# A change to a kernel

A Trainium2 kernel in raw Bass. Each change is traced through the code before it is run; then its result is given, and at the end why.

## The inputs

From the reference program:

~~~python
D_MODEL = 1024
BATCH = 1
SEQ = 512
DEPTH = 2
HEAD_DIM = 64
BLOCK = 128
SWA_HEADS = D_MODEL // (2 * HEAD_DIM)
SWA_KV_HEADS = SWA_HEADS // 4
SWA_GROUP = SWA_HEADS // SWA_KV_HEADS
WINDOW = 128
RWKV_HEADS = D_MODEL // (2 * HEAD_DIM)
RWKV_DIM = RWKV_HEADS * HEAD_DIM
DECAY_LORA = 64
ICLR_LORA = 64
GATE_LORA = 128
FOX_HEADS = D_MODEL // HEAD_DIM
FOX_DIM = FOX_HEADS * HEAD_DIM
D_FF = 2816
PLE_DIM = 256
N_EVEN = (DEPTH + 1) // 2
N_ODD = DEPTH // 2
NORM_EPS = 1e-6
GN_EPS = 64e-5
L2_EPS = 1e-12
SWA_Q = SWA_HEADS * HEAD_DIM
SWA_KV = SWA_KV_HEADS * HEAD_DIM
SWA_COLS = SWA_Q + 2 * SWA_KV
RWKV_COLS = 3 * RWKV_DIM + DECAY_LORA + ICLR_LORA + GATE_LORA
RWKV_SPLITS = [RWKV_DIM, 2 * RWKV_DIM, 3 * RWKV_DIM,
               3 * RWKV_DIM + DECAY_LORA, 3 * RWKV_DIM + DECAY_LORA + ICLR_LORA]
EVEN_IN = SWA_COLS + RWKV_COLS
EVEN_OUT = SWA_Q + RWKV_DIM
FOX_IN = 3 * FOX_DIM + FOX_HEADS
kernel_name = "hybrid_swa_rwkv7_fox_macaron"
~~~

The reference program's inputs, by name, type and shape:

~~~text
x: float32 [1, 512, 1024]
p: float32 [2, 1, 512, 256]
ffn1_norm: float32 [2, 1024]
ffn1_w_gu: float32 [2, 1024, 5632]
ffn1_w_down: float32 [2, 2816, 1024]
mix_norm: float32 [2, 1024]
ffn2_norm: float32 [2, 1024]
ffn2_w_gu: float32 [2, 1024, 5632]
ffn2_w_down: float32 [2, 2816, 1024]
ple_norm: float32 [2, 1024]
ple_w_gate: float32 [2, 1024, 1024]
ple_w_proj: float32 [2, 256, 1024]
even_w_in: float32 [1, 1024, 2560]
even_w_out: float32 [1, 1024, 1024]
swa_sinks: float32 [1, 8]
rwkv_mu: float32 [1, 1792]
rwkv_w0: float32 [1, 512]
rwkv_w2: float32 [1, 64, 512]
rwkv_a0: float32 [1, 512]
rwkv_a2: float32 [1, 64, 512]
rwkv_g2: float32 [1, 128, 512]
rwkv_k_k: float32 [1, 512]
rwkv_k_a: float32 [1, 512]
rwkv_r_k: float32 [1, 8, 64]
rwkv_ln_w: float32 [1, 512]
rwkv_ln_b: float32 [1, 512]
fox_w_in: float32 [1, 1024, 3088]
fox_b_f: float32 [1, 16]
fox_w_out: float32 [1, 1024, 1024]
final_norm: float32 [1024]
~~~

## The kernel

This version passes the check below. Parts that the changes do not touch are left out, as marked.

~~~python
import math
from contextlib import ExitStack
import concourse.bass as bass
from concourse import mybir
F32 = mybir.dt.float32
F32R = mybir.dt.float32r
ALU = mybir.AluOpType
ACT = mybir.ActivationFunctionType
AX = mybir.AxisListType
P = 128
T = 512
DM = 1024
DT = DM // P
# ... lines 14 to 16 left out
PLE = 256
FOX_HEADS = 16
# ... lines 19 to 27 left out
NB = T // P
MASKED = 1e30
PT = PLE // P
HD = 64
# ... lines 32 to 60 left out
class Jobs:
    FIRST = 2
    def __init__(self):
        self.tiles = []
        self.phases = {}
    def phase(self, name, tiles):
        self.phases[name] = (len(self.tiles) + self.FIRST, len(tiles))
        self.tiles += tiles
    def of(self, n):
        n -= self.FIRST
        return self.tiles[n] if n < len(self.tiles) else 0
def trunk(nc, dram, out, stages=STAGES):
    ctx = ExitStack()
    with ctx:
        def sb(name, shape, dt=F32, stack=ctx):
            return stack.enter_context(nc.sbuf_tensor(name, shape, dt))
        def sem(name):
            return ctx.enter_context(nc.semaphore(name))
        jobs = Jobs()
        norms = {}
        stage_base = {}
        for st in stages:
            stage_base[st] = len(jobs.tiles) + jobs.FIRST
            norms[st] = len(norms)
# ... lines 85 to 89 left out
            elif st.startswith("ple"):
                jobs.phase(st, [DT + PT] * DT)
# ... lines 92 to 97 left out
        norms["final"] = len(norms)
        mixers = {st: k for k, st in enumerate(s for s in stages if s[:3] in ("fox", "eve"))}
# ... lines 100 to 102 left out
        for st in stages:
# ... lines 104 to 106 left out
        ple_index = {st: k for k, st in enumerate(s for s in stages if s.startswith("ple"))}
        gain_of = {"ffn1": "ffn1_norm", "ffn2": "ffn2_norm", "ple": "ple_norm", "even": "mix_norm",
                   "fox": "mix_norm"}
        vectors = [dram[gain_of[st[:-2]]][int(st[-1])] for st in stages] + [dram["final_norm"]]
        rwkv = {}
        if "even_0" in stages:
            for name in ("mu", "w0", "a0", "k_k", "k_a", "r_k", "ln_w", "ln_b"):
                v = dram["rwkv_" + name][0]
                rwkv[name] = sum(u.shape[0] for u in vectors) // P
                vectors.append(v.rearrange("h d -> (h d)") if name == "r_k" else v)
        VECS = sum(v.shape[0] for v in vectors) // P
        x = sb("x", [P, DT, T])
        vec_rows = sb("vec_rows", [VECS, P])
        vecs = sb("vecs", [P, VECS])
        gains = vecs[:, 0:len(norms) * DT].rearrange("p (n d) -> p n d", d=DT)
# ... lines 122 to 127 stand in the diff
        def view(name, shape, dt=F32):
            with ExitStack() as s:
                if offset[0]:
                    s.enter_context(nc.sbuf_tensor("ahead_of_" + name, [P, offset[0] // 4], F32))
                t = s.enter_context(nc.sbuf_tensor(name, shape, dt))
            offset[0] += -(-4 * math.prod(shape[1:]) // 32) * 32
# ... lines 134 to 136 left out
        act_in, act_out, other, prod, sq, sq_sum, rms, rinv = [
            view(name, [P, T]) for name in "act_in act_out other prod sq sq_sum rms rinv".split()]
        at(W)
        w_raw = [view(f"w_raw{s}", [P, 2 * DT, P]) for s in range(2)]
        w_hi = [view(f"w_hi{s}", [P, 2 * DT, P], F32R) for s in range(2)]
        w_lo = [view(f"w_lo{s}", [P, 2 * DT, P], F32R) for s in range(2)]
# ... lines 143 to 150 left out
        emb_hi = view("emb_hi", [P, PT, T], F32R)
        emb_lo = view("emb_lo", [P, PT, T], F32R)
# ... lines 153 to 156 left out
        rows_in = view("rows_in", [P, T // P, DM])
        rows_out = view("rows_out", [P, T // P, DM])
        scaled = view("scaled", [P, DT, T])
# ... lines 160 to 230 left out
        tmp = [[act_in, act_out, other, prod, sq, sq_sum, rms, rinv], []]
# ... lines 232 to 239 left out
            we.append(view(f"we{q}", [P, 2, NC, C]))
        cum_dram = nc.dram_tensor("cum_dram", [FOX_HEADS, T], F32, kind="Internal").ap()
        bank = [ctx.enter_context(nc.psum_tensor(f"bank{b}", [P, T], F32)) for b in range(8)]
        consts_ready = sem("consts_ready")
        rows_loaded = [sem(f"rows_loaded{b}") for b in range(T // P)]
# ... lines 245 to 250 stand in the diff
        job_done = sem("job_done")
        banks_free = sem("banks_free")
        x_ready = sem("x_ready")
        xn_hi_ready = sem("xn_hi_ready")
        xn_ready = sem("xn_ready")
        sq_ready = sem("sq_ready")
        sq_sum_ready = sem("sq_sum_ready")
        ms_ready = sem("ms_ready")
        rms_ready = sem("rms_ready")
# ... lines 260 to 265 left out
        xt_ready = sem("xt_ready")
        scaled_ready = sem("scaled_ready")
        ot_ready = sem("ot_ready")
        ot_by_vector = sem("ot_by_vector")
        ot_by_scalar = sem("ot_by_scalar")
# ... lines 271 to 274 left out
        emb_ready = sem("emb_ready")
# ... lines 276 to 306 left out
        def each_job(e, name, step, peel_first=False):
            base, count = jobs.phases[name]
            lead = 2 if peel_first else 0
            for j in range(lead):
                step(base + j, j, (base + j) % 2, jobs.of(base + j + 2))
            if count - 2 > lead:
                with e.Fori(0, (count - 2 - lead) // 2) as i:
                    for s in range(2):
                        step(i * 2 + (base + lead + s), i * 2 + (lead + s), (base + lead + s) % 2,
                             jobs.of(base + lead + s + 2))
            for j in range(count - 2, count):
                step(base + j, j, (base + j) % 2, jobs.of(base + j + 2))
        def loads_due(n, slot):
            return 32 * (n // 2) if isinstance(n, int) else n * 16 - 16 * slot
        def load_tiles(e, n, slot, first, tiles, src):
            e.dma_start(w_raw[slot][:, first:first + tiles], src).then_inc(w_loaded[slot], 16)
        def split_hi(act, n, slot, tiles):
            if tiles:
                act.wait_ge(w_loaded[slot], loads_due(n, slot))
                nc.scalar.copy(w_hi[slot][:, 0:tiles], w_raw[slot][:, 0:tiles]).then_inc(w_hi_ready, 1)
        def split_lo(dve, n, slot, tiles):
            if tiles:
                dve.wait_ge(w_hi_ready, n + 1)
                nc.vector.tensor_tensor(w_lo[slot][:, 0:tiles], w_raw[slot][:, 0:tiles],
                                        w_hi[slot][:, 0:tiles].bitcast(F32),
                                        ALU.subtract).then_inc(w_ready, 1)
        def product(dst, slot, first, tiles, hi, lo, before=None):
            for k in range(tiles):
                if before is not None:
                    before(k)
                w = (w_hi[slot][:, first + k], w_lo[slot][:, first + k])
                nc.tensor.matmul(dst, w[0], hi[:, k], start=k == 0, stop=False)
                nc.tensor.matmul(dst, w[1], hi[:, k], start=False, stop=False)
                last = nc.tensor.matmul(dst, w[0], lo[:, k], start=False, stop=k == tiles - 1)
            return last
        def gain_hi(act, norm, d):
            if norm == norms["final"]:
                act.wait_ge(x_ready, d + (DT * norm + 1))
# ... lines 345 to 351 stand in the diff
            if norm == norms["final"]:
                return
            dve.wait_ge(xn_hi_ready, d + (DT * norm + 1))
            nc.vector.scalar_tensor_tensor(xn_lo[:, ds(d)], x[:, ds(d)], gains[:, norm, ds(d)],
                                           xn_hi[:, ds(d)].bitcast(F32), ALU.mult,
                                           ALU.subtract).then_inc(xn_ready, 1)
        def square_sum(pool, norm):
            pool.wait_ge(x_ready, DT * norm + 1)
# ... lines 360 to 370 stand in the diff
            if norm:
                pe.wait_ge(rms_ready, norm)
            nc.tensor.matmul(bank[4][:], ones[:], sq_sum[:], start=True, stop=True).then_inc(ms_ready, 1)
        def root(act, norm):
            act.wait_ge(ms_ready, norm + 1)
            if norm:
                act.wait_ge(rinv_ready, norm)
            nc.scalar.activation(rms[:], bank[4][:], ACT.Sqrt, bias=eps_col[:],
                                 scale=1.0 / DM).then_inc(rms_ready, 1)
        def inverse(dve, norm):
            dve.wait_ge(rms_ready, norm + 1)
            nc.vector.reciprocal(rinv[:], rms[:]).then_inc(rinv_ready, 1)
        def ffn_load(e, st, w_gu, w_down):
            gu = w_gu.rearrange("(k p) f -> p k f", p=P)
            f0 = 0
            for half, tiles in enumerate(HALVES):
                def up(n, j, slot, _):
                    e.wait_ge(w_ready, n - 1)
# ... lines 389 to 391 left out
                each_job(e, f"{st}up{half}", up)
                down_rows = w_down[f0 * P:(f0 + tiles) * P].rearrange("(k p) f -> p k f", p=P)
                def down(n, j, slot, _):
                    e.wait_ge(w_ready, n - 1)
                    for k in (0, tiles // 2):
                        load_tiles(e, n, slot, k, tiles // 2,
                                   down_rows[:, k:k + tiles // 2, ds(j * P, P)])
                each_job(e, f"{st}down{half}", down)
                f0 += tiles
        def ffn_tensor(pe, st):
            norm = norms[st]
            h0 = h_base[st]
# ... lines 404 to 415 stand in the diff
                    first = isinstance(j, int) and j == 0
                    pe.wait_ge(w_ready, n + 1)
                    pe.wait_ge(banks_free, n - 1)
                    product(bank[2 * slot][:], slot, 0, tiles, h_hi, h_lo,
                            (lambda k: pe.wait_ge(h_ready, h0 + k + 1)) if first else None
                            ).then_inc(job_done, 1)
                each_job(pe, f"{st}down{half}", down, peel_first=True)
                h0 += tiles
# ... lines 424 to 429 stand in the diff
                    act.wait_ge(job_done, n + 1)
                    split_hi(act, n + 2, slot, ahead)
                    act.wait_ge(act_in_ready, j + (g0 + 1))
                    nc.scalar.activation(act_out[:], act_in[:], ACT.Silu).then_inc(act_out_ready, 1)
                    act.wait_ge(prod_ready, j + (h0 + 1))
                    nc.scalar.copy(h_hi[:, ds(j)], prod[:]).then_inc(h_hi_ready, 1)
                each_job(act, f"{st}up{half}", up)
                g0 += tiles
                h0 += tiles
                def down(n, j, slot, ahead):
                    if half:
                        gain_hi(act, norm + 1, j)
                    act.wait_ge(job_done, n + 1)
                    split_hi(act, n + 2, slot, ahead)
                each_job(act, f"{st}down{half}", down)
# ... lines 445 to 450 stand in the diff
                def up(n, j, slot, ahead):
                    dve.wait_ge(job_done, n + 1)
                    nc.vector.tensor_tensor(act_in[:], bank[2 * slot][:], rinv[:],
                                            ALU.mult).then_inc(act_in_ready, 1)
                    nc.vector.tensor_tensor(other[:], bank[2 * slot + 1][:], rinv[:],
                                            ALU.mult).then_inc(banks_free, 1)
                    split_lo(dve, n + 2, slot, ahead)
                    dve.wait_ge(act_out_ready, j + (g0 + 1))
                    dve.wait_ge(banks_free, n + 1)
# ... lines 460 to 462 left out
                    nc.vector.tensor_tensor(h_lo[:, ds(j)], prod[:], h_hi[:, ds(j)].bitcast(F32),
                                            ALU.subtract).then_inc(h_ready, 1)
                each_job(dve, f"{st}up{half}", up)
                g0 += tiles
                h0 += tiles
                def down(n, j, slot, ahead):
                    dve.wait_ge(job_done, n + 1)
                    step = nc.vector.scalar_tensor_tensor(x[:, ds(j)], bank[2 * slot][:], 0.5,
                                                          x[:, ds(j)], ALU.mult, ALU.add)
                    if half:
                        step.then_inc(x_ready, 1)
                        dve.wait_ge(x_ready, j + (DT * (norm + 1) + 1))
                        dve.sem_inc(banks_free, 1)
                        gain_lo(dve, norm + 1, j)
                    else:
                        step.then_inc(banks_free, 1)
                    split_lo(dve, n + 2, slot, ahead)
                each_job(dve, f"{st}down{half}", down)
        def ple_load_rows(e, st, p):
            e.wait_ge(job_done, stage_base[stages[norms[st] - 1]])
            e.dma_start(emb_rows[:], p.rearrange("(b p) c -> p b c", p=P)).then_inc(emb_loaded, 16)
        def ple_load(e, st, w_gate, w_proj):
            gate = w_gate.rearrange("(k p) c -> p k c", p=P)
            proj = w_proj.rearrange("(k p) c -> p k c", p=P)
            def job(n, j, slot, _):
                e.wait_ge(w_ready, n - 1)
                load_tiles(e, n, slot, 0, DT, gate[:, :, ds(j * P, P)])
                load_tiles(e, n, slot, DT, PT, proj[:, :, ds(j * P, P)])
            each_job(e, st, job)
        def ple_tensor(pe, st):
            norm, m = norms[st], ple_index[st]
            def job(n, j, slot, _):
                first = isinstance(j, int) and j == 0
                pe.wait_ge(w_ready, n + 1)
                pe.wait_ge(banks_free, n - 1)
                product(bank[2 * slot][:], slot, 0, DT, xn_hi, xn_lo,
                        (lambda k: pe.wait_ge(xn_ready, DT * norm + k + 1)) if first else None)
                if first:
                    mean_square(pe, norm)
                    pe.wait_ge(emb_loaded, 16 * (m + 1))
                    for k in range(PT):
                        for b in range(T // P):
                            last = nc.tensor.transpose(bank[5 + k][:, b * P:(b + 1) * P],
                                                       emb_rows[:, b, k * P:(k + 1) * P], ident[:])
                        last.then_inc(emb_t_ready, 1)
                    pe.wait_ge(emb_ready, PT * (m + 1))
                product(bank[2 * slot + 1][:], slot, DT, PT, emb_hi, emb_lo).then_inc(job_done, 1)
            each_job(pe, st, job, peel_first=True)
        def ple_scalar(act, st):
            norm, m = norms[st], ple_index[st]
            for k in range(PT):
                act.wait_ge(emb_t_ready, PT * m + k + 1)
                nc.scalar.copy(emb_hi[:, k], bank[5 + k][:]).then_inc(emb_hi_ready, 1)
            root(act, norm)
            def job(n, j, slot, ahead):
                act.wait_ge(job_done, n + 1)
                split_hi(act, n + 2, slot, ahead)
                act.wait_ge(act_in_ready, j + (gated_base[st] + 1))
                nc.scalar.activation(act_out[:], act_in[:], ACT.Sigmoid).then_inc(act_out_ready, 1)
                if norm + 1 == norms["final"]:
                    gain_hi(act, norm + 1, j)
            each_job(act, st, job)
            if norm + 1 < norms["final"]:
                with act.Fori(0, DT) as d:
                    gain_hi(act, norm + 1, d)
        def ple_vector(dve, st):
            norm, m = norms[st], ple_index[st]
            for k in range(PT):
                dve.wait_ge(emb_hi_ready, PT * m + k + 1)
                nc.vector.tensor_tensor(emb_lo[:, k], bank[5 + k][:], emb_hi[:, k].bitcast(F32),
                                        ALU.subtract).then_inc(emb_ready, 1)
            inverse(dve, norm)
            dve.wait_ge(rinv_ready, norm + 1)
            def job(n, j, slot, ahead):
                dve.wait_ge(job_done, n + 1)
                nc.vector.tensor_tensor(act_in[:], bank[2 * slot][:], rinv[:],
                                        ALU.mult).then_inc(act_in_ready, 1)
                split_lo(dve, n + 2, slot, ahead)
                dve.wait_ge(act_out_ready, j + (gated_base[st] + 1))
                nc.vector.tensor_tensor(prod[:], act_out[:], bank[2 * slot + 1][:],
                                        ALU.mult).then_inc(banks_free, 1)
                dve.wait_ge(banks_free, n + 1)
                nc.vector.tensor_tensor(x[:, ds(j)], x[:, ds(j)], prod[:], ALU.add).then_inc(x_ready, 1)
            each_job(dve, st, job)
            if norm + 1 < norms["final"]:
                with dve.Fori(0, DT) as d:
                    gain_lo(dve, norm + 1, d)
        def out_load(e, st, w_out):
            rows = w_out.rearrange("(k p) c -> p k c", p=P)
            def job(n, j, slot, _):
                e.wait_ge(w_ready, n - 1)
# ... lines 554 to 556 left out
        def out_tensor(pe, st):
            y0 = DT * mixers[st]
            def job(n, j, slot, _):
                first = isinstance(j, int) and j == 0
                pe.wait_ge(w_ready, n + 1)
                pe.wait_ge(banks_free, n - 1)
                product(bank[2 * slot][:], slot, 0, DT, y_hi, y_lo,
                        (lambda k: pe.wait_ge(y_ready, y0 + k + 1)) if first else None
                        ).then_inc(job_done, 1)
            each_job(pe, st + "out", job, peel_first=True)
        def out_scalar(act, st):
            def job(n, j, slot, ahead):
                gain_hi(act, norms[st] + 1, j)
                act.wait_ge(job_done, n + 1)
                split_hi(act, n + 2, slot, ahead)
            each_job(act, st + "out", job)
        def out_vector(dve, st):
            norm = norms[st] + 1
            def job(n, j, slot, ahead):
                dve.wait_ge(job_done, n + 1)
                nc.vector.tensor_tensor(x[:, ds(j)], bank[2 * slot][:], x[:, ds(j)],
                                        ALU.add).then_inc(x_ready, 1)
                dve.wait_ge(x_ready, j + (DT * norm + 1))
                dve.sem_inc(banks_free, 1)
# ... lines 581 to 589 left out
        def even_load(e, st, w_in):
# ... lines 591 to 593 left out
            for j, pair in enumerate(pairs):
                e.wait_ge(w_ready, base + j - 1)
                for part, col in enumerate(pair):
                    load_tiles(e, base + j, (base + j) % 2, part * DT, DT, cols[:, :, col:col + P])
            for m in range(2):
                n = base + 2 + m
                e.wait_ge(w_ready, n - 1)
                for part in range(2):
                    load_tiles(e, n, n % 2, part * DT, DT, cols[:, :, (2 * m + part) * P:][:, :, 0:P])
            with e.Fori(0, 3 * RP // 4) as i:
                for j in range(2):
                    n = i * 2 + (base + 4 + j)
                    e.wait_ge(w_ready, n - 1)
# ... lines 607 to 609 left out
        def even_tensor(pe, st):
            norm = norms[st]
            base = jobs.phases[st + "in"][0]
            def groups(first, last):
                for g in range(first, last):
                    n = base + g // (2 * DT)
                    slot, k, t = n % 2, g % DT, g % (2 * DT)
                    if t == 0:
                        pe.wait_ge(w_ready, n + 1)
                        pe.wait_ge(banks_free, n - 1)
# ... lines 620 to 628 left out
            def logits(a, u):
                if u == 0:
                    pe.wait_ge(banks_free, base + 2 + a // 2 + 1)
# ... lines 632 to 694 left out
        def even_scalar(act, st):
# ... lines 696 to 701 left out
            def exponents(a):
                for h in range(2):
# ... lines 704 to 706 left out
                    for n in range(NB):
                        nc.scalar.activation(swa_p[:, h, n], swa_logit[:, h, n], ACT.Exp,
                                             bias=swa_nm[:, h, n:n + 1], accum_out=swa_sum[:, h, n:n + 1])
                    nc.scalar.activation(swa_esink[:, h], swa_nm[:, h], ACT.Exp,
                                         bias=swa_sink[:, 2 * a + h:2 * a + h + 1]
# ... lines 712 to 718 left out
            def values_hi(a):
                act.wait_ge(E["swa_o_done"], a + 1)
                nc.scalar.copy(y_hi[:, a], bank[6][:]).then_inc(y_hi_ready, 1)
# ... lines 722 to 741 left out
        def even_vector(dve, st):
# ... lines 743 to 756 left out
            dve.sem_inc(banks_free, 1)
# ... lines 758 to 761 left out
            nc.vector.tensor_tensor(lora_in[:, 1, 1:T + 1], bank[2 * slot + 1][:], rinv[:],
                                    ALU.mult).then_inc(banks_free, 1)
            split_lo(dve, base + 3, slot, jobs.of(base + 3))
            dve.wait_ge(banks_free, base + 2)
            dve.wait_ge(E["lora_zeroed"], 1)
            for t, (diff, mixed) in enumerate(((prod, act_in), (act_out, other))):
                nc.vector.tensor_tensor(diff[:], lora_in[:, t, 0:T], lora_in[:, t, 1:T + 1],
                                        ALU.subtract).then_inc(E["lora_step"], 1)
# ... lines 770 to 820 left out
            def values_lo(a):
                dve.wait_ge(y_hi_ready, y0 + a + 1)
                nc.vector.tensor_tensor(y_lo[:, a], bank[6][:], y_hi[:, a].bitcast(F32),
                                        ALU.subtract).then_inc(y_ready, 1)
            def step(k):
# ... lines 826 to 837 left out
                mm.then_inc(banks_free, 1)
# ... lines 839 to 854 left out
        def even_pool(pool, st):
# ... lines 856 to 886 left out
            def shift(k):
                pool.wait_ge(banks_free, base + 2 + k + 1)
                if k >= 4:
                    pool.wait_ge(E["hb_mixed"], 2 * (k - 3))
                for t in range(2):
                    i = 2 * (k - 2) + t
                    nc.gpsimd.tensor_tensor(hb_diff[k % 2][t][:], hb[:, i, 0:T], hb[:, i, 1:T + 1],
                                            ALU.subtract).then_inc(E["hb_diff"], 1)
# ... lines 895 to 1070 left out
        def rwkv_scalar(act, st):
            def copy(dst, src, name, scale=1.0):
                nc.scalar.activation(dst, src, ACT.Copy, scale=scale).then_inc(step(name), 1)
            for h in range(2):
# ... lines 1075 to 1078 left out
                for q in range(2):
                    due(act, "lora", h, q)
                    nc.scalar.activation(tmp[q][0][:], rb(q, 0)[:], ACT.Sigmoid, bias=vec("w0", h, q))
                    nc.scalar.activation(tmp[q][1][:], rb(q, 1)[:], ACT.Sigmoid,
                                         bias=vec("a0", h, q)).then_inc(step("sigmoids"), 1)
# ... lines 1084 to 1127 left out
                for q in range(2):
                    due(act, "gn_summed", h, q)
                    nc.scalar.activation(gn_dev[:, q], gn_sum[:, q], ACT.Sqrt, bias=gn_eps[:],
                                         scale=1.0 / HD).then_inc(step("gn_std"), 1)
                for q in range(2):
                    due(act, "y_done", h, q)
                    nc.scalar.copy(y_hi[:, 2 * h + RP + q], tmp[q][6][:]).then_inc(y_hi_ready, 1)
        def rwkv_vector(dve, st):
# ... lines 1136 to 1149 left out
            for h in range(2):
# ... lines 1151 to 1160 left out
                for q in range(2):
                    nc.vector.tensor_scalar(bk[:, q, 1], tmp[q][1][:], 1.0, vec("k_a", h, q),
                                            ALU.subtract, ALU.mult).then_inc(step("ka"), 1)
# ... lines 1164 to 1231 left out
                for q in range(2):
                    due(dve, "gq", h, q)
                    due(dve, "diag", h, q)
                    for odd, src in split(q, 3, 0):
                        def of(ap):
                            return ap.rearrange("p w (c t) -> p c w t", t=C)[:, odd::2]
# ... lines 1238 to 1280 left out
        def rwkv_constants(pool):
# ... lines 1282 to 1287 left out
            def select(m, op, base, pattern, channel):
                for hh in range(2):
                    half = m[hh * HD:(hh + 1) * HD]
# ... lines 1291 to 1354 left out
        def fox_load(e, st, w_in):
            base = jobs.phases[st + "in"][0]
            cols = w_in.rearrange("(k p) c -> p k c", p=P)
            e.wait_ge(w_ready, base - 1)
# ... lines 1359 to 1363 left out
            with e.Fori(0, PAIRS) as i:
                n = i * 2 + (base + 1)
                slot = (base + 1) % 2
                e.wait_ge(w_ready, n - 1)
                for part in range(2):
                    load_tiles(e, n, slot, part * DT, DT, cols[:, :, ds(i * P + part * DM, P)])
                e.wait_ge(w_ready, n)
# ... lines 1371 to 1373 left out
        def fox_tensor(pe, st):
# ... lines 1375 to 1377 left out
            pe.wait_ge(w_ready, base + 1)
            pe.wait_ge(banks_free, base - 1)
# ... lines 1380 to 1382 left out
            def iteration(i, project, attend, multiply):
# ... lines 1384 to 1386 left out
                def groups(first, last):
                    if not project:
                        return
                    for g in range(first, last):
                        job, k = g // (2 * DT), g % DT
                        sl = slot if job == 0 else 1 - slot
                        if g == 0 or g == 2 * DT:
                            pe.wait_ge(w_ready, n + job + 1)
                            pe.wait_ge(banks_free, n + job - 1)
# ... lines 1396 to 1403 left out
                def logits(u):
                    if not attend:
                        return
                    if u == 0:
                        pe.wait_ge(banks_free, n - 1)
# ... lines 1409 to 1498 left out
        def fox_scalar(act, st):
# ... lines 1500 to 1507 left out
            nc.scalar.activation(prod[0:FOX_HEADS], act_out[0:FOX_HEADS], ACT.Ln,
                                 bias=ones[0:FOX_HEADS, 0:1]).then_inc(z_log_ready, 1)
            act.wait_ge(job_done, base + 1)
            split_hi(act, base + 2, slot, jobs.of(base + 2))
            def values_hi(a):
                act.wait_ge(o_done, a + 1)
                nc.scalar.copy(y_hi[:, ds(a)], bank[6][:]).then_inc(y_hi_ready, 1)
            def iteration(i, project, attend, multiply, ahead_a, ahead_b):
# ... lines 1516 to 1518 left out
                def exponent(u):
# ... lines 1520 to 1523 left out
                    for h in range(2):
                        act.wait_ge(max_ready, a * (2 * NB) + (2 * u + h + 1))
                        nc.scalar.activation(fox_logit[:, h, at:at + cols], fox_logit[:, h, at:at + cols],
                                             ACT.Exp, bias=fox_nmax[:, qb, h:h + 1],
                                             accum_out=fox_sum[:, qb, h:h + 1]).then_inc(exp_ready, 1)
# ... lines 1529 to 1570 left out
        def fox_vector(dve, st):
# ... lines 1572 to 1579 left out
            nc.vector.tensor_tensor(act_in[g], bank[2 * slot][g, :], rinv[g], ALU.mult).then_inc(banks_free, 1)
            dve.wait_ge(banks_free, base + 1)
# ... lines 1582 to 1587 left out
            nc.vector.scalar_tensor_tensor(rms[g], act_in[g], 0.0, prod[g], ALU.min,
                                           ALU.subtract).then_inc(log_f_ready, 1)
# ... lines 1590 to 1592 left out
            nc.vector.tensor_tensor_scan(fox_cum[:], act_out[g], rms[g], 0.0, ALU.mult,
                                         ALU.add).then_inc(cum_ready, 1)
            split_lo(dve, base + 2, slot, jobs.of(base + 2))
            def values_lo(a):
                dve.wait_ge(y_hi_ready, a + (y0 + 1))
                nc.vector.tensor_tensor(y_lo[:, ds(a)], bank[6][:], y_hi[:, ds(a)].bitcast(F32),
                                        ALU.subtract).then_inc(y_ready, 1)
            def iteration(i, project, attend, multiply, ahead_a, ahead_b):
# ... lines 1601 to 1603 left out
                def logits(u):
# ... lines 1605 to 1612 left out
                    for h in range(2):
                        if qb:
                            nc.vector.scalar_tensor_tensor(
                                fox_logit[:, h, at:at + qb * P], bank[4 + h][:, 0:qb * P], cq[h],
                                fox_c[:, h, 0:qb * P], ALU.add, ALU.subtract)
                        nc.vector.scalar_tensor_tensor(
                            fox_logit[:, h, at + qb * P:at + cols], bank[4 + h][:, qb * P:cols], cq[h],
                            fox_cm[:, h, qb], ALU.add, ALU.subtract).then_inc(logit_ready, 1)
# ... lines 1621 to 1630 left out
                if not (isinstance(i, int) and i == 0):
                    dve.wait_ge(job_done, n)
                    nc.vector.tensor_tensor(fox_v[:], bank[2 * (1 - slot_a)][:], rinv[:],
                                            ALU.mult).then_inc(v_ready, 1)
                    dve.wait_ge(v_ready, i)
                    dve.sem_inc(banks_free, 1)
                    split_lo(dve, n + 1, 1 - slot_a, ahead_b)
# ... lines 1638 to 1647 left out
                if project:
                    dve.wait_ge(job_done, n + 1)
                    nc.vector.scalar_tensor_tensor(fox_q[:], bank[2 * slot_a][:], HD ** -0.5, rinv[:],
                                                   ALU.mult, ALU.mult)
                    nc.vector.tensor_tensor(fox_k[:], bank[2 * slot_a + 1][:], rinv[:],
                                            ALU.mult).then_inc(banks_free, 1)
                    split_lo(dve, n + 2, slot_a, ahead_a)
            A, B = 2 * DT, DT
            out0, out1 = jobs.of(base + 1 + 2 * PAIRS), jobs.of(base + 2 + 2 * PAIRS)
# ... lines 1657 to 1662 left out
            with dve.Fori(2, PAIRS - 1) as i:
# ... lines 1664 to 1667 left out
        def fox_pool(pool, st):
# ... lines 1669 to 1693 left out
                    for h in range(2):
                        nc.gpsimd.tensor_tensor(
                            fox_logit[:, h, at:at + cols], fox_logit[:, h, at:at + cols],
                            fox_rcp[:, NB - 1 - u, h:h + 1].broadcast_to([P, cols]), ALU.mult
                        ).then_inc(p_ready, 1)
            pair(0, False)
# ... lines 1700 to 1707 stand in the diff
        @block.sync
        def _(sp):
            for b in range(T // P):
                sp.dma_start(rows_in[:, b], dram["x"][0, b * P:(b + 1) * P, :]).then_inc(rows_loaded[b], 16)
            for st in stages:
                layer = int(st[-1])
                if st.startswith("ffn"):
                    ffn_load(sp, st, dram[st[:4] + "_w_gu"][layer], dram[st[:4] + "_w_down"][layer])
                elif st.startswith("ple"):
                    ple_load(sp, st, dram["ple_w_gate"][layer], dram["ple_w_proj"][layer])
                elif st.startswith("even"):
                    even_load(sp, st, dram["even_w_in"][0])
                    out_load(sp, st, dram["even_w_out"][0])
# ... lines 1721 to 1729 stand in the diff
        @block.gpsimd
        def _(pool):
            nc.gpsimd.memset(ones[:], 1.0).then_inc(consts_ready, 1)
            nc.gpsimd.memset(eps_col[:], EPS).then_inc(consts_ready, 1)
# ... lines 1734 to 1743 stand in the diff
                elif st.startswith("fox"):
                    fox_pool(pool, st)
            square_sum(pool, final)
        @block.tensor
# ... lines 1748 to 1766 stand in the diff
                elif st.startswith("ple"):
                    ple_tensor(pe, st)
                elif st.startswith("even"):
                    even_tensor(pe, st)
                    rwkv_tensor(pe, st)
                    out_tensor(pe, st)
# ... lines 1773 to 1811 stand in the diff
                elif st.startswith("ple"):
                    ple_scalar(act, st)
                elif st.startswith("even"):
                    even_scalar(act, st)
                    rwkv_scalar(act, st)
                    out_scalar(act, st)
# ... lines 1818 to 1849 stand in the diff
                elif st.startswith("ple"):
                    ple_vector(dve, st)
                elif st.startswith("even"):
                    even_vector(dve, st)
                    rwkv_vector(dve, st)
                    out_vector(dve, st)
                elif st.startswith("fox"):
                    fox_vector(dve, st)
                    out_vector(dve, st)
# ... lines 1859 to 1868 stand in the diff
    from concourse import mybir as _mybir
    from concourse.bass_utils import run_bass_kernel_spmd as _run
    nc = _bacc.Bacc("TRN2", target_bir_lowering=False, num_devices=1)
    arrays, dram = {}, {}
    for name, a in inputs.items():
        arrays[f"in_{name}_dram"] = a = _np.ascontiguousarray(a)
        dram[name] = nc.dram_tensor(f"in_{name}_dram", a.shape, _mybir.dt.from_np(a.dtype),
# ... lines 1876 to 1880 left out
~~~

## The check

Each version is built for the chip and then run in the instruction-level simulator with its race detector on. The run must end, and the outputs must be finite and agree with the reference within bounds. A version can fail by a data race, a semaphore race, a deadlock, NaN or inf, wrong values, a read of memory that it has not written, or a refusal by the build. The simulator fills memory that was never written with NaN and refuses most reads of bytes that still belong to an earlier tile.

## Change 1, to the kernel above

~~~diff
--- before.py
+++ after.py
@@ -122,6 +122,7 @@
         ident = sb("ident", [P, P])
         ones = sb("ones", [P, P])
         eps_col = sb("eps_col", [P, 1])
+        row_ss = sb("row_ss", [P, T // P])
         offset = [0]
         def at(kib):
             offset[0] = int(kib * 1024)
@@ -245,6 +246,15 @@
         vecs_t_ready = sem("vecs_t_ready")
         vecs_ready = sem("vecs_ready")
         vecs_loaded = sem("vecs_loaded")
+        first_gain_loaded = sem("first_gain_loaded")
+        first_gain_t_ready = sem("first_gain_t_ready")
+        first_gain_ready = sem("first_gain_ready")
+        row_squared = sem("row_squared")
+        x_by_vector = sem("x_by_vector")
+        x_by_scalar = sem("x_by_scalar")
+        w_first_half = sem("w_first_half")
+        w_second_half = sem("w_second_half")
+        last_squared = sem("last_squared")
         w_loaded = [sem(f"w_loaded{s}") for s in range(2)]
         w_hi_ready = sem("w_hi_ready")
         w_ready = sem("w_ready")
@@ -345,7 +355,8 @@
                 nc.scalar.activation(scaled[:, ds(d)], x[:, ds(d)], ACT.Copy,
                                      scale=gains[:, norm, ds(d)]).then_inc(scaled_ready, 1)
                 return
-            act.wait_ge(x_ready, d + (DT * norm + 1))
+            if norm:
+                act.wait_ge(x_ready, d + (DT * norm + 1))
             nc.scalar.activation(xn_hi[:, ds(d)], x[:, ds(d)], ACT.Copy,
                                  scale=gains[:, norm, ds(d)]).then_inc(xn_hi_ready, 1)
         def gain_lo(dve, norm, d):
@@ -360,11 +371,11 @@
             if norm:
                 pool.wait_ge(ms_ready, norm)
             nc.gpsimd.tensor_tensor(sq_sum[:], x[:, 0], x[:, 0], ALU.mult).then_inc(sq_sum_ready, 1)
-            with pool.Fori(1, DT) as d:
+            with pool.Fori(1, DT - 1 if norm == norms["final"] else DT) as d:
                 pool.wait_ge(x_ready, d + (DT * norm + 1))
                 pool.wait_ge(sq_sum_ready, d + DT * norm)
                 nc.gpsimd.tensor_tensor(sq[:], x[:, ds(d)], x[:, ds(d)], ALU.mult).then_inc(sq_ready, 1)
-                pool.wait_ge(sq_ready, d + (DT - 1) * norm)
+                pool.wait_ge(sq_ready, d + (DT - 1) * (norm - 1))
                 nc.gpsimd.tensor_tensor(sq_sum[:], sq_sum[:], sq[:], ALU.add).then_inc(sq_sum_ready, 1)
         def mean_square(pe, norm):
             pe.wait_ge(sq_sum_ready, DT * (norm + 1))
@@ -404,12 +415,22 @@
             for half, tiles in enumerate(HALVES):
                 def up(n, j, slot, _):
                     first = half == 0 and isinstance(j, int) and j == 0
-                    pe.wait_ge(w_ready, n + 1)
-                    pe.wait_ge(banks_free, n - 1)
+                    if first and norm == 0:
+                        pe.wait_ge(w_first_half, 1)
+                        pe.wait_ge(x_by_vector, 1)
+                        pe.wait_ge(x_by_scalar, 1)
+                    else:
+                        pe.wait_ge(w_ready, n + 1)
+                        pe.wait_ge(banks_free, n - 1)
                     product(bank[2 * slot][:], slot, 0, DT, xn_hi, xn_lo,
                             (lambda k: pe.wait_ge(xn_ready, DT * norm + k + 1)) if first else None)
                     if first:
                         mean_square(pe, norm)
+                    if first and norm == 0:
+                        pe.wait_ge(vecs_loaded, 16 * (len(vectors) - 1))
+                        nc.tensor.transpose(bank[5][:, 0:VECS], vec_rows[:], ident[0:VECS, 0:VECS]
+                                            ).then_inc(vecs_t_ready, 1)
+                        pe.wait_ge(w_ready, n + 1)
                     product(bank[2 * slot + 1][:], slot, DT, DT, xn_hi, xn_lo).then_inc(job_done, 1)
                 each_job(pe, f"{st}up{half}", up, peel_first=half == 0)
                 def down(n, j, slot, _):
@@ -424,6 +445,8 @@
         def ffn_scalar(act, st):
             norm = norms[st]
             root(act, norm)
+            if norm == 0:
+                act.wait_ge(vecs_ready, 1)
             h0, g0 = h_base[st], gated_base[st]
             for half, tiles in enumerate(HALVES):
                 def up(n, j, slot, ahead):
@@ -445,6 +468,9 @@
         def ffn_vector(dve, st):
             norm = norms[st]
             inverse(dve, norm)
+            if norm == 0:
+                dve.wait_ge(vecs_t_ready, 1)
+                nc.vector.tensor_copy(vecs[:, DT:VECS], bank[5][:, DT:VECS]).then_inc(vecs_ready, 1)
             dve.wait_ge(rinv_ready, norm + 1)
             h0, g0 = h_base[st], gated_base[st]
             for half, tiles in enumerate(HALVES):
@@ -1700,8 +1726,9 @@
             with pool.Fori(1, PAIRS) as a:
                 pair(a, True)
         final = norms["final"]
+        out_order = [q for q in range(2 * NB) if q != NB - 1] + [NB - 1]
         def out_bank(q):
-            return bank[(5, 6, 7, 0, 1, 2, 3, 5)[q]]
+            return bank[(4, 5, 6, 7, 0, 1, 2, 3)[q]]
         def out_rows(q):
             return rows_out[:, q % NB, q // NB * T:(q // NB + 1) * T]
         first_jobs = range(jobs.FIRST, jobs.FIRST + 2)
@@ -1721,9 +1748,9 @@
                 elif st.startswith("fox"):
                     fox_load(sp, st, dram["fox_w_in"][0])
                     out_load(sp, st, dram["fox_w_out"][0])
-            for q in range(2 * NB):
+            for i, q in enumerate(out_order):
                 half, b = divmod(q, NB)
-                sp.wait_ge(ot_by_scalar if q % 2 else ot_by_vector, q // 2 + 1)
+                sp.wait_ge(ot_by_scalar if i % 2 else ot_by_vector, i // 2 + 1)
                 sp.dma_start(out[0, b * P:(b + 1) * P, half * T:(half + 1) * T], out_rows(q)
                              ).then_inc(out_stored, 16)
             sp.wait_ge(out_stored, 16 * 2 * NB)
@@ -1734,10 +1761,22 @@
             pool.wait_ge(consts_ready, 1)
             nc.gpsimd.affine_select(out=ident[:], in_=ones[:], compare_op=ALU.is_equal, fill=0.0, base=0,
                                     pattern=[[-1, P]], channel_multiplier=1).then_inc(consts_ready, 1)
+            row = 0
+            for i, v in enumerate(vectors):
+                if i:
+                    pool.dma_start(vec_rows[row:row + v.shape[0] // P, :],
+                                   v.rearrange("(d p) -> d p", p=P)).then_inc(vecs_loaded, 16)
+                row += v.shape[0] // P
+            for n in first_jobs:
+                pool.wait_ge(w_hi_ready, n + 1)
+                nc.gpsimd.tensor_tensor(w_lo[n % 2][:, DT:2 * DT], w_raw[n % 2][:, DT:2 * DT],
+                                        w_hi[n % 2][:, DT:2 * DT].bitcast(F32), ALU.subtract
+                                        ).then_inc(w_second_half, 1)
             for st in stages:
                 if st.startswith("ple"):
                     ple_load_rows(pool, st, dram["p"][int(st[-1]), 0])
-                square_sum(pool, norms[st])
+                if norms[st]:
+                    square_sum(pool, norms[st])
                 if st.startswith("even"):
                     even_pool(pool, st)
                     rwkv_pool(pool, st)
@@ -1748,19 +1787,18 @@
         def _(pe):
             pe.sem_inc(job_done, jobs.FIRST)
             pe.wait_ge(consts_ready, 3)
-            for d in range(DT):
-                if d == 4:
-                    pe.wait_ge(vecs_loaded, 16 * len(vectors))
-                    nc.tensor.transpose(bank[0][:, 0:VECS], vec_rows[:], ident[0:VECS, 0:VECS]
-                                        ).then_inc(vecs_t_ready, 1)
-                if d >= 4:
-                    pe.wait_ge(x_ready, d - 3)
-                for b in range(T // P):
-                    if d == 0:
-                        pe.wait_ge(rows_loaded[b], 16)
-                    last = nc.tensor.transpose(bank[4 + d % 4][:, b * P:(b + 1) * P],
+            pe.wait_ge(first_gain_loaded, 16)
+            nc.tensor.transpose(bank[7][:, 0:DT], vec_rows[0:DT], ident[0:DT, 0:DT]
+                                ).then_inc(first_gain_t_ready, 1)
+            for b in range(T // P):
+                pe.wait_ge(rows_loaded[b], 16)
+                for d in range(DT):
+                    if b == 0 and d == 7:
+                        pe.wait_ge(first_gain_ready, 1)
+                    last = nc.tensor.transpose(bank[d][:, b * P:(b + 1) * P],
                                                rows_in[:, b, d * P:(d + 1) * P], ident[:])
-                last.then_inc(xt_ready, 1)
+                    if b == T // P - 1:
+                        last.then_inc(xt_ready, 1)
             for st in stages:
                 if st.startswith("ffn"):
                     ffn_tensor(pe, st)
@@ -1773,39 +1811,52 @@
                 elif st.startswith("fox"):
                     fox_tensor(pe, st)
                     out_tensor(pe, st)
-            for q in range(2 * NB):
+            def turn_rows(q):
                 half, b = divmod(q, NB)
-                if q == 3:
-                    pe.wait_ge(sq_sum_ready, DT * (final + 1))
-                    pe.wait_ge(rms_ready, final)
-                    for k in range(NB):
-                        mm = nc.tensor.matmul(bank[4][:, k:k + 1], sq_sum[:, k * P:(k + 1) * P],
-                                              ones[:, 0:1], start=True, stop=True)
-                    mm.then_inc(ms_ready, 1)
-                    pe.wait_ge(banks_free, jobs.FIRST + len(jobs.tiles))
-                if q == 7:
-                    pe.wait_ge(ot_by_vector, 1)
                 for k in range(4):
-                    d = 4 * half + k
-                    if b == 0:
-                        pe.wait_ge(scaled_ready, d + 1)
                     last = nc.tensor.transpose(out_bank(q)[:, k * P:(k + 1) * P],
-                                               scaled[:, d, b * P:(b + 1) * P], ident[:])
+                                               scaled[:, 4 * half + k, b * P:(b + 1) * P], ident[:])
                 last.then_inc(ot_ready, 1)
+            pe.wait_ge(sq_sum_ready, DT * final + DT - 1)
+            pe.wait_ge(emb_ready, PT * 2)
+            for b in range(NB):
+                nc.tensor.matmul(bank[7][:, b:b + 1], sq_sum[:, b * P:(b + 1) * P], ones[:, 0:1],
+                                 start=b == 0, stop=False)
+            pe.wait_ge(rms_ready, final)
+            pe.wait_ge(scaled_ready, DT // 2)
+            for q in range(NB - 1):
+                turn_rows(q)
+            pe.wait_ge(last_squared, 1)
+            for b in range(NB):
+                mm = nc.tensor.matmul(bank[7][:, b:b + 1], sq[:, b * P:(b + 1) * P], ones[:, 0:1],
+                                      start=False, stop=b == NB - 1)
+            mm.then_inc(ms_ready, 1)
+            pe.wait_ge(banks_free, jobs.FIRST + len(jobs.tiles))
+            pe.wait_ge(scaled_ready, DT)
+            for q in range(NB, 2 * NB):
+                turn_rows(q)
+            pe.wait_ge(rms_ready, final + 1)
+            turn_rows(NB - 1)
         @block.scalar
         def _(act):
-            row = 0
-            for v in vectors:
-                act.dma_start(vec_rows[row:row + v.shape[0] // P, :],
-                              v.rearrange("(d p) -> d p", p=P)).then_inc(vecs_loaded, 16)
-                row += v.shape[0] // P
+            act.dma_start(vec_rows[0:DT, :], vectors[0].rearrange("(d p) -> d p", p=P)
+                          ).then_inc(first_gain_loaded, 16)
             act.sem_inc(w_hi_ready, jobs.FIRST)
-            act.wait_ge(vecs_ready, 1)
-            for d in range(DT):
-                if d in (1, 4):
-                    n = first_jobs[d // 4]
-                    split_hi(act, n, n % 2, jobs.of(n))
+            for b in range(T // P):
+                act.wait_ge(rows_loaded[b], 16)
+                nc.scalar.activation(rows_out[:, b], rows_in[:, b], ACT.Square, accum_out=row_ss[:, b:b + 1]
+                                     ).then_inc(row_squared, 1)
+            act.wait_ge(first_gain_ready, 1)
+            for d in range(1, DT, 2):
+                act.wait_ge(xt_ready, d + 1)
+                nc.scalar.copy(x[:, d], bank[d][:]).then_inc(x_by_scalar, 1)
+                act.wait_ge(x_by_vector, d // 2 + 1)
+                gain_hi(act, 0, d - 1)
+                if d == 1:
+                    split_hi(act, first_jobs[0], first_jobs[0] % 2, jobs.of(first_jobs[0]))
+                act.wait_ge(x_by_scalar, d // 2 + 1)
                 gain_hi(act, 0, d)
+            split_hi(act, first_jobs[1], first_jobs[1] % 2, jobs.of(first_jobs[1]))
             for st in stages:
                 if st.startswith("ffn"):
                     ffn_scalar(act, st)
@@ -1818,32 +1869,58 @@
                 elif st.startswith("fox"):
                     fox_scalar(act, st)
                     out_scalar(act, st)
+            act.wait_ge(sq_sum_ready, DT * final + DT - 1)
+            nc.scalar.activation(sq[:], x[:, DT - 1], ACT.Square).then_inc(last_squared, 1)
             act.wait_ge(ms_ready, final + 1)
             act.wait_ge(rinv_ready, final)
-            nc.scalar.activation(rms[:, 0:NB], bank[4][:, 0:NB], ACT.Sqrt, bias=eps_col[:],
+            nc.scalar.activation(rms[:, 0:NB], bank[7][:, 0:NB], ACT.Sqrt, bias=eps_col[:],
                                  scale=1.0 / DM).then_inc(rms_ready, 1)
             act.wait_ge(rinv_ready, final + 1)
-            for q in range(1, 2 * NB, 2):
-                act.wait_ge(ot_ready, q + 1)
-                nc.scalar.activation(out_rows(q), out_bank(q)[:], ACT.Copy, scale=rinv[:, q % NB:q % NB + 1]
-                                     ).then_inc(ot_by_scalar, 1)
+            for i, q in enumerate(out_order):
+                if i % 2:
+                    act.wait_ge(ot_ready, i + 1)
+                    nc.scalar.activation(out_rows(q), out_bank(q)[:], ACT.Copy,
+                                         scale=rinv[:, q % NB:q % NB + 1]).then_inc(ot_by_scalar, 1)
         @block.vector
         def _(dve):
             dve.sem_inc(w_ready, jobs.FIRST)
             dve.sem_inc(banks_free, jobs.FIRST)
-            for d in range(DT + 3):
-                if d < DT:
-                    dve.wait_ge(xt_ready, d + 1)
-                    nc.vector.tensor_copy(x[:, d], bank[4 + d % 4][:]).then_inc(x_ready, 1)
-                if d == 3:
-                    dve.wait_ge(vecs_t_ready, 1)
-                    nc.vector.tensor_copy(vecs[:], bank[0][:, 0:VECS]).then_inc(vecs_ready, 1)
-                    dve.wait_ge(vecs_ready, 1)
-                if d >= 3:
-                    gain_lo(dve, 0, d - 3)
-                if d in (4, 8):
-                    n = first_jobs[d // 8]
-                    split_lo(dve, n, n % 2, jobs.of(n))
+            def split_first_half(n):
+                dve.wait_ge(w_hi_ready, n + 1)
+                nc.vector.tensor_tensor(w_lo[n % 2][:, 0:DT], w_raw[n % 2][:, 0:DT],
+                                        w_hi[n % 2][:, 0:DT].bitcast(F32), ALU.subtract
+                                        ).then_inc(w_first_half, 1)
+            def from_rows(d):
+                dve.wait_ge(xt_ready, d + 1)
+                nc.vector.tensor_copy(x[:, d], bank[d][:]).then_inc(x_by_vector, 1)
+            dve.wait_ge(consts_ready, 3)
+            dve.wait_ge(first_gain_t_ready, 1)
+            nc.vector.tensor_copy(vecs[:, 0:DT], bank[7][:, 0:DT]).then_inc(first_gain_ready, 1)
+            for b in range(T // P):
+                dve.wait_ge(row_squared, b + 1)
+                nc.vector.tensor_scalar(sq_sum[:, b * P:(b + 1) * P], ident[:], row_ss[:, b:b + 1], None,
+                                        ALU.mult).then_inc(sq_sum_ready, DT // (T // P))
+            from_rows(0)
+            from_rows(2)
+            dve.wait_ge(first_gain_ready, 1)
+            dve.wait_ge(x_by_vector, 1)
+            gain_lo(dve, 0, 0)
+            from_rows(4)
+            split_first_half(first_jobs[0])
+            from_rows(6)
+            for d in range(1, DT):
+                if d % 2:
+                    dve.wait_ge(x_by_scalar, d // 2 + 1)
+                else:
+                    dve.wait_ge(x_by_vector, d // 2 + 1)
+                gain_lo(dve, 0, d)
+            dve.sem_inc(x_ready, DT)
+            for k, n in enumerate(first_jobs):
+                if k:
+                    split_first_half(n)
+                dve.wait_ge(w_first_half, k + 1)
+                dve.wait_ge(w_second_half, k + 1)
+                dve.sem_inc(w_ready, 1)
             for st in stages:
                 if st.startswith("ffn"):
                     ffn_vector(dve, st)
@@ -1859,10 +1936,11 @@
             dve.wait_ge(rms_ready, final + 1)
             nc.vector.reciprocal(rinv[:, 0:NB], rms[:, 0:NB]).then_inc(rinv_ready, 1)
             dve.wait_ge(rinv_ready, final + 1)
-            for q in range(0, 2 * NB, 2):
-                dve.wait_ge(ot_ready, q + 1)
-                nc.vector.tensor_scalar(out_rows(q), out_bank(q)[:], rinv[:, q % NB:q % NB + 1], None,
-                                        ALU.mult).then_inc(ot_by_vector, 1)
+            for i, q in enumerate(out_order):
+                if i % 2 == 0:
+                    dve.wait_ge(ot_ready, i + 1)
+                    nc.vector.tensor_scalar(out_rows(q), out_bank(q)[:], rinv[:, q % NB:q % NB + 1], None,
+                                            ALU.mult).then_inc(ot_by_vector, 1)
 def kernel(**inputs):
     import numpy as _np
     import concourse.bacc as _bacc
~~~

### Trace

1. Hunks in order.
 - `row_ss` [P,4] is added.
 - Nine semaphores are added.
 - `gain_hi` drops its `x_ready` wait at norm 0.
 - `square_sum` runs to DT-1 for the final norm, and its `sq_ready` base becomes `(DT - 1) * (norm - 1)`.
 - `ffn_tensor`'s first job gets new waits and a transpose of `vec_rows` into bank 5.
 - `ffn_scalar` waits `vecs_ready`; `ffn_vector` copies `vecs[:, DT:VECS]`.
 - `out_order` and `out_bank` change, with SP's store order.
 - Pool loads vectors 1 onward and computes the second half of `w_lo` for jobs 2 and 3.
 - PE's opening transposes fill banks 0 to 7 block by block; its tail splits the final mean square over bank 7.
 - ACT squares `rows_in` into `rows_out` and copies odd x tiles.
 - DVE copies even x tiles, builds `sq_sum` from `ident`, and splits first halves.

2. Opening PSUM traffic. PE transposes the first gain into `bank[7][:, 0:DT]`, and DVE copies it with `first_gain_ready`. Does the b=0, d=7 transpose overwrite bank 7 under that read? `pe.wait_ge(first_gain_ready, 1)` stands immediately before it. Later trips b=1..3 follow on PE. `xt_ready` rises only in b=3, so bank d is complete when the count is d+1. DVE then reads banks 0, 2, 4, 6 and ACT reads 1, 3, 5, 7, while PE writes only higher banks.

3. Reuse of those banks. Job 2 has slot 0 and writes banks 0 and 1; `x_by_vector` 1 and `x_by_scalar` 1 say both were copied. The product waits `xn_ready` 1 to 8. The eighth comes from `gain_lo(dve, 0, 7)`, which follows waits for `x_by_scalar` 4 and `x_by_vector` 4 on DVE. So banks 2 to 7 are all evacuated before `mean_square` writes bank 4, the vector transpose writes bank 5, and job 3 writes banks 2 and 3.

4. First mean square by value. ACT computes each token's square sum over 1024 features into `row_ss[:, b]`. DVE writes `ident * row_ss` into `sq_sum[:, b*P:(b+1)*P]`, a diagonal. The ones matmul sums over partitions and gives each column its token's sum on every partition, as before. DVE waits `consts_ready` 3 for `ident` and `row_squared` b+1. The counts go 2, 4, 6, 8 with `DT // (T // P)` = 2, and PE waits for 8. The increment of 2 on a compute instruction is a question: the Trainium skill's overview says compute semaphores step by 1. The Trainium skill does not say that an engine's completion update cannot carry another amount, so this stays a residual risk of refusal.

5. Scratch in `rows_out` at the start. Could it overlap live views? `rows_in`, `rows_out`, `scaled` are printed consecutively with no `at` between them, so `rows_out` is the 16 KiB between two others. `rows_in` had to be clear of the starting weights and xn; `scaled` is written while the last ple jobs still read weights, xn and emb. A 48 KiB weight group does not fit in that gap. The `at` lines are left out, so the exact addresses are not visible. Views that reuse the region later are written after DVE has waited `row_squared` 4.

6. ACT and DVE interlock. ACT d=1: `xt_ready` 2, copy x1, `x_by_vector` 1, `gain_hi` 0, `split_hi` for job 2, own `x_by_scalar` 1, `gain_hi` 1. DVE: rows 0, 2, then `gain_lo` 0 needing `xn_hi_ready` 1, which ACT gives. ACT d=5 needs `x_by_vector` 3 from `from_rows(4)`, which needs only `xt_ready` 5. `from_rows(6)` follows `split_first_half(2)` needing `w_hi_ready` 3, already issued by ACT at d=1. ACT d=7 needs `x_by_vector` 4, then. No cycle. `split_hi` for job 3 has `w_loaded[1]` at 32, loaded when `w_ready` reaches 2, the initial value.

7. Weights. PE's first product uses tiles 0 to 7 of `w_lo[0]`, covered by `w_first_half` 1, which also implies `w_hi`. The second product waits `w_ready` 3. DVE raises that after `w_first_half` 1 and `w_second_half` 1, so Pool's half is covered. Job 3 has `w_ready` 4 after both counts of 2. SP overwrites `w_raw[0]` for job 4 at `w_ready` 3, when both readers have finished. The Pool operands are all SBUF, legal for that engine.

8. Remaining vectors. The first gain has its own semaphore; Pool's DMAs total `16 * (len(vectors) - 1)`, and only the full total is awaited, as the skill's DMA page demands. The transpose of all `vec_rows` follows both waits on PE. DVE copies columns DT onward and does not wait for `vecs_ready` before reading them in `gain_lo(dve, 1, ...)`. The skill's VectorE page warns that the drain does not secure such a read. It is ordered instead by `xn_hi_ready`, since ACT waited `vecs_ready` 1 before `gain_hi` at norm 1. DVE waits `vecs_t_ready` after `inverse`, while PE's transpose needs only the DMA and follows `mean_square`: no cycle.

9. Counts after the removals. `square_sum(pool, 0)` gave 7 to `sq_ready`; the base `(norm - 1)` gives 0 at norm 1. The eight `sq_sum_ready` counts now come from DVE, and Pool's first addition waits `ms_ready` 1, behind PE's wait for 8, so two incrementers cannot mix. `x_ready` gets 8 by `sem_inc`, and no remaining wait at norm 0 uses it. At norm 1, counts 9 to 16 come from later DVE instructions that follow in order. DVE's in-place updates of odd tiles follow its `x_by_scalar` waits.

10. Final sum. Pool adds d=1..6, so the count ends at 8*final + 7, the value PE and ACT await. ACT then overwrites `sq`; the last add has completed. It reads x tile 7: `gain_hi(act, final, 7)` earlier on ACT waited `x_ready` 8*final + 8. PE's bank 7 group starts with `start=b == 0`. Does that spoil columns 1 to 3? By the skill's PSUM page the start clears bits over the bank, so columns 1 to 3 overwrite. The second group with `start=False` finds all four bits set and adds. Transposes between go to banks 4, 5, 6, whose bits are separate.

11. Output. Bank 4 is released by `rms_ready` final, banks 5 and 6 by `emb_ready` 4 (two ple stages of PT=2), banks 0 to 3 by the full `banks_free`, and bank 7 by `rms_ready` final+1. PE turns 0,1,2,4,5,6,7,3, equal to `out_order`. DVE takes q=0,2,5,7 and ACT q=1,4,6,3, each on `ot_ready` i+1; SP's i//2+1 matches. `scaled_ready` 4 covers half 0 and 8 covers half 1. ACT needs `rinv_ready` final+1 from DVE, which needs only ACT's sqrt, so the late q=3 does not close a cycle.

12. Weighing. No fault is found in the printed lines. The riskiest new access is PE's reuse of opening banks 2 to 7, closed by the `xn_ready` wait for k=7 behind `dve.wait_ge(x_by_scalar, d // 2 + 1)`. The residual doubts are the hidden address of `rows_out` and the increment of 2. The forecast is that the version passes.

Verdict before the run: it passes the check (chance of passing: 80 in 100).

### Result

The version passed the check. It also gave the right result on a Trainium2 chip.

## Why change 1 passed

A near version failed with a data race:

~~~text
PsumBankConflict: PSUM bank conflict (core 0): DVE READ(bank0) and the earlier Activation READ(bank0) both use PSUM bank 0, partitions 0-31, and nothing orders them: the earlier instruction is Activation instruction #794 and engine DVE is only synchronized with Activation instructions through #792.
Prior Instruction I-11602 : ACT Activation wait:S[ot_ready]>=4 out=[dt.float32@rows_out_set+512:[[4096, 128], [1, 512]]] in=[dt.float32@bank0_set:[[512, 128], [1, 512]], 0, dt.float32@rinv_set:[[512, 128], [1, 1]], 0] func=ActivationFunctionType.Copy  update:S[ot_by_scalar]++1
[cut]
~~~

From that version to this one:

~~~diff
--- before.py
+++ after.py
@@ -1937,8 +1937,9 @@
             nc.vector.reciprocal(rinv[:, 0:NB], rms[:, 0:NB]).then_inc(rinv_ready, 1)
             dve.wait_ge(rinv_ready, final + 1)
-            for q in range(0, 2 * NB, 2):
-                dve.wait_ge(ot_ready, q + 1)
-                nc.vector.tensor_scalar(out_rows(q), out_bank(q)[:], rinv[:, q % NB:q % NB + 1], None,
-                                        ALU.mult).then_inc(ot_by_vector, 1)
+            for i, q in enumerate(out_order):
+                if i % 2 == 0:
+                    dve.wait_ge(ot_ready, i + 1)
+                    nc.vector.tensor_scalar(out_rows(q), out_bank(q)[:], rinv[:, q % NB:q % NB + 1], None,
+                                            ALU.mult).then_inc(ot_by_vector, 1)
 def kernel(**inputs):
     import numpy as _np
~~~

The easiest break is the final evacuation. PE now issues `out_order` = 0, 1, 2, 4, 5, 6, 7, 3, so `ot_ready` counts positions rather than q, and ACT and DVE must divide the same list. ACT takes `if i % 2`: q = 1, 4, 6, 3. DVE takes `if i % 2 == 0`: q = 0, 2, 5, 7. All eight appear once, and `out_bank` gives each q its own bank, so no two engines read one bank here.

The near version left DVE on `for q in range(0, 2 * NB, 2)`: q = 0, 2, 4, 6. Then q = 4 (bank 0) and q = 6 (bank 2) belong to both engines. The message shows this: ACT's `wait:S[ot_ready]>=4` is i = 3, q = 4, writing `rows_out_set+512` from `bank0_set`, and DVE also reads bank 0. In its loop DVE waited only on `ot_ready`, which PE raises, so nothing ordered it behind ACT's read. By the code, q = 5 and 7 would also never have been evacuated to `rows_out` by either engine (inferred; the report ends at the race).

The deciding rule is in the PSUM page and the message: two engines' accesses to one bank and quadrant collide, reads against reads included, so they need an order.

The trace in hindsight. Step 11 decided it: "DVE takes q=0,2,5,7 and ACT q=1,4,6,3, each on `ot_ready` i+1". Recounted, that is a full split of the list, which is exactly what the near version lacked; its `out_bank` already gave one bank per q. The pass settles the doubt in step 4 that a compute instruction's increment of 2 might be refused. It also settles, for the simulator and for the chip run, the placement of `rows_out` in step 5, which rested on left-out `at` lines and an inference about the gap. Step 11's release of banks 5 and 6 by `emb_ready` 4 relies on two ple stages, which `DEPTH = 2` and the wait's `PT * 2` suggest but no printed stage list shows.

To carry over. When work shared by two engines is reordered by a list, write out which items and PSUM banks each engine takes under the new order, and check that every consumer loop uses the list and each item falls to exactly one engine.
